# A change to a kernel

A Trainium2 kernel in raw Bass. Each change is traced through the code before it is run; then its result is given, and at the end why.

## The inputs

From the reference program:

~~~python
D_MODEL = 1024
BATCH = 1
SEQ = 256
DEPTH = 1
DEC_BATCH = 8
DEC_SEQ = 1
PAST_LEN = 2048
PAGE_SIZE = 128
MLA_HEADS = 8
Q_LORA = 256
KV_LORA = 128
QK_NOPE = 128
QK_ROPE = 64
V_HEAD = 128
ROPE_THETA = 10000.0
ATTN_SCALE = (QK_NOPE + QK_ROPE) ** -0.5
Q_BLOCK = 128
GLA_HEADS = 4
GLA_DK = 128
GLA_DV = 256
GLA_RANK = 16
GLA_TAU = 16.0
GLA_CHUNK = 64
N_MEM = 256
MEM_HEADS = 4
MEM_HEAD_DIM = 128
N_EXPERTS = 32
TOP_K = 4
D_FF = 1024
SWIGLU_LIMIT = 7.0
SWIGLU_ALPHA = 1.702
EPS = 1e-6
MLA_V_WIDTH = MLA_HEADS * V_HEAD
GLA_K_WIDTH = GLA_HEADS * GLA_DK
GLA_V_WIDTH = GLA_HEADS * GLA_DV
MEM_WIDTH = MEM_HEADS * MEM_HEAD_DIM
IN_SPLITS = (Q_LORA, KV_LORA, QK_ROPE, GLA_K_WIDTH, GLA_K_WIDTH, GLA_V_WIDTH, GLA_V_WIDTH, GLA_RANK, D_MODEL, D_MODEL)
D_IN = Q_LORA + KV_LORA + QK_ROPE + 2 * GLA_K_WIDTH + 2 * GLA_V_WIDTH + GLA_RANK + 2 * D_MODEL
kernel_name = "hybrid_mla_gla_moe_decode_step"
~~~

The reference program's inputs, by name, type and shape:

~~~text
x_prompt: float32 [1, 256, 1024]
x_sample: float32 [8, 1, 1024]
cache_kv_latent: float32 [1, 160, 128, 128]
cache_k_rope: float32 [1, 160, 128, 64]
state_gla: float32 [1, 8, 4, 128, 256]
cache_mem_k: float32 [1, 8, 256, 4, 128]
cache_mem_v: float32 [1, 8, 256, 4, 128]
page_table: int32 [8, 16]
mem_prompt: float32 [1, 256, 1024]
g_attn: float32 [1, 1024]
w_in: float32 [1, 1024, 5584]
g_q: float32 [1, 256]
g_kv: float32 [1, 128]
w_uq: float32 [1, 256, 1536]
w_uk: float32 [1, 128, 8, 128]
w_uv: float32 [1, 128, 8, 128]
w_a2: float32 [1, 16, 512]
b_a: float32 [1, 512]
g_gla: float32 [1, 256]
w_o_mla: float32 [1, 1024, 1024]
w_o_gla: float32 [1, 1024, 1024]
w_out: float32 [1, 1024, 1024]
g_mem: float32 [1, 1024]
w_mk: float32 [1, 1024, 512]
w_mv: float32 [1, 1024, 512]
g_cross: float32 [1, 1024]
w_mq: float32 [1, 1024, 512]
w_mo: float32 [1, 512, 1024]
g_ffn: float32 [1, 1024]
w_router: float32 [1, 1024, 32]
b_router: float32 [1, 32]
w_gate_up: float32 [1, 32, 1024, 2048]
b_gate_up: float32 [1, 32, 2048]
w_down: float32 [1, 32, 1024, 1024]
b_down: float32 [1, 32, 1024]
g_final: float32 [1024]
~~~

## The kernel

This version passes the check below. Parts that the changes do not touch are left out, as marked.

~~~python
from contextlib import ExitStack
import numpy as np
import concourse.bass as bass
from concourse import mybir
ALU = mybir.AluOpType
ACT = mybir.ActivationFunctionType
F32 = mybir.dt.float32
I32 = mybir.dt.int32
U32 = mybir.dt.uint32
AX = mybir.AxisListType.X
P = 128
D = 1024
KC = D // P
PROMPT, SAMPLE = 256, 8
T = PROMPT + SAMPLE
TILES = [(0, 128), (128, 128), (256, 8)]
H_MLA, NOPE, ROPE, LORA = 8, 128, 64, 128
H_GLA, DK, DV, CH = 4, 128, 256, 64
NCH = PROMPT // CH
H_MEM, NMEM = 4, 256
NE, TOPK, DFF = 32, 4, 1024
CAP = 64
SEATS = CAP - SAMPLE
MAX_PASS = -(-PROMPT // SEATS)
# ... lines 25 to 41 left out
N_CONST = sum(n for _, n in CONSTS.values())
KEPT = CONSTS["before"][0] + CONSTS["before"][1]
A_NORMED, A_TABLE = 19840, 19840 + KC * T
# ... lines 45 to 86 left out
LIN = (["cq0", "cq1", "ckv", "kr", "rotk", "mk0"]
# ... lines 88 to 96 left out
       + [f"mq{h}" for h in range(4)] + ["xs", "xh0", "xh1", "xpv0", "xpv1", "xh2", "xpick", "xh3"]
       + [f"mo{c}" for c in range(8)] + ["lg", "lt0", "lt1", "lt2", "rk"])
LI = {n: i for i, n in enumerate(LIN)}
NORM_CHUNKS = {3: 2, 4: 1, 1: 1}
BY_CHUNK = ()
TURN = (["gains0", "gains1", "uk0", "uk1"] + [f"m{c}" for c in range(8)]
# ... lines 103 to 105 left out
        + [f"xk{b}_{g}" for b in range(8) for g in range(2)] + ["xp0", "xp1", "xst", "xp2", "xp3"]
        + ["cwt"])
TI = {n: i for i, n in enumerate(TURN)}
# ... lines 109 to 111 left out
RI = {n: i for i, (n, _) in enumerate(RING)}
# ... lines 113 to 120 left out
def build(nc, ins, outs, consts, gains):
    (x_prompt, x_sample, cache_lat, cache_rope, state_gla, mem_k_in, mem_v_in, page_table, mem_prompt, w_in,
# ... lines 123 to 126 left out
    with ctx:
        sems = {}
        def S(name):
            if name not in sems:
                sems[name] = ctx.enter_context(nc.semaphore("s_" + name))
            return sems[name]
        def sb(name, n, dt=F32, p=P):
            return ctx.enter_context(nc.sbuf_tensor(name, [p, n], dt))
        B = [ctx.enter_context(nc.psum_tensor(f"bank{i}", [P, 512], F32)) for i in range(8)]
        TURN_BANKS, SCORE_BANK = [B[5], B[6]], B[7]
        SCORE_BANKS = [B[7], B[4]]
# ... lines 138 to 142 left out
        A = sb("arena", ARENA)
        normed = A[:, A_NORMED:A_NORMED + KC * T]
        table = A[:, A_TABLE:A_TABLE + N_CONST - KEPT]
        whole = sb("npass", 4, I32)
        def con(name, p=P):
            o, n = CONSTS[name]
            return C[0:p, o:o + n] if o < KEPT else table[0:p, o - KEPT:o - KEPT + n]
        ident, ones = con("ident"), con("ones")
# ... lines 151 to 155 left out
        def view(o, n, b=None):
            v = A[:, o:o + n]
            return v if b is None else v.rearrange("p (a b) -> p a b", b=b)
        X = ring[:, 4 * SLOT:6 * SLOT]
        def xview(o, n, b=None):
            v = X[:, o:o + n]
            return v if b is None else v.rearrange("p (a b) -> p a b", b=b)
        h_T = resid[:].rearrange("p (c t) -> p c t", t=T)
        n_T = normed.rearrange("p (c t) -> p c t", t=T)
# ... lines 165 to 170 stand in the diff
            v = view(o[0], n, b)
            o[0] += n
            return v
        cq, ckvT, krT, rotk = small(2 * T, T), small(T), small(T), small(T)
        rstd = small(T, T)
        past_max = small(4, 2)
        past_bias, past_sum, past_own, past_inv = (small(2) for _ in range(4))
# ... lines 178 to 182 left out
        KTl, KTr = [view(a, 1024) for a in KEYS_LATENT], [view(a, 512) for a in KEYS_ROPE]
# ... lines 184 to 186 left out
        ukT = view(7328, 1024)
        mk_tok = [view(7328 + 512 * i, 512) for i in range(2)]
        own_lat, own_rope = (view(18480 + 256 * i, 256).rearrange("p (b k) -> p b k", k=32) for i in range(2))
        copies = view(1024, 512)
        own_rows = view(19248, 256, 128)
        pages = view(19504, 24)
# ... lines 193 to 195 left out
        PAST_BANKS = [B[4], B[5], B[6], B[7]]
        exps = view(19728, 4)
        w_r, w_ga, w_a2_sb = view(A_SMALL, 256), view(A_SMALL + 256, 128), A[0:16, A_SMALL + 384:A_SMALL + 896]
        ga = A[0:16, 18816:18816 + T]
        b_r = sb("b_router_sb", NE)
        def lin_bank(name):
            return B[LI[name] % 4]
        def turn_bank(name):
            return B[7] if name == "cwt" else TURN_BANKS[TI[name] % 2]
# ... lines 205 to 208 left out
        def lin_done(eng, name):
            eng.wait_ge(S("product_out"), LI[name] + 1)
# ... lines 211 to 220 left out
        x_tok = xview(0, 3072, D)
        m_tok = xview(3072, 2048, D)
        memT = xview(6144, 2048, NMEM)
        gain_rows = view(4160 + 512, 128)
        wuk = view(10496, 1024)
        X_BANK = [B[i] for i in (0, 1, 2, 3, 7, 4, 5, 6)]
        row_sums = view(14806, 5)
        square_junk = [view(a, 1024) for a in (8384, 9408, 16432, 17456, 11520)]
# ... lines 229 to 236 left out
        gqT, gkT = view(15408, 1056, T), view(15408 + 1056, 1056, T)
        gla, gb = view(2048, 1056, T), view(2048 + 1056, 1056, T)
        gvT = big5
        q_pairs, q_turned = view(6272, 4 * T, T), view(11552, 4 * T, T)
        ge, gtmp = view(17520, 1056, T), xview(4096, 1056, T)
        states = view(2048, 4096).rearrange("p (h c v) -> p h c v", h=H_GLA, c=NCH)
        q_wide = view(18816, 1024).rearrange("p (h b k) -> p h b k", h=H_GLA, k=32)
        o_smp = xview(5152, 256)
        st_buf = [view(2048 + 1024 * i, 1024, DV) for i in range(4)]
# ... lines 246 to 248 left out
        vs_tok, ks_tok, row_mask = view(A_SMALL + 256, 512), A[0:64, 14816:15072], view(15072, 32)
        k_rows = slot(3)[0:64, 0:2048].rearrange("p (b n) -> p b n", b=SAMPLE)
        def row_parts(name):
# ... lines 252 to 254 left out
            if name == "ks":
                return [(ks_tok[32 * g:32 * g + SAMPLE, :], SAMPLE, (256 * g, 256 * g + 256)) for g in range(2)]
# ... lines 257 to 260 left out
            return [(vs_tok[32 * g:32 * g + SAMPLE, :], SAMPLE, (0, 512))]
        o_tok = view(12608, 2048, D)
# ... lines 263 to 266 left out
        qx, xo = view(4160, 1056, T), view(4160 + 1056, 1056, T)
        Kx = view(11520, 8192).rearrange("p (b t n) -> p b t n", b=8, t=2)
        KxT = [view(10496 + 1024 * b, 1024, NMEM) for b in range(8)]
        Vx = [xview(1024 * b, 1024, 512) for b in range(8)]
        xq_wide = view(8384, 1024)
        xov = [view(9408 + 512 * i, 512) for i in range(2)]
        xatt = [view(6272 + 512 * i, 512, NMEM) for i in range(2)]
        xattT = [view(7296 + 512 * i, 512, PROMPT) for i in range(2)]
        xs, xsT = view(2048, 256), view(2304, 256, P)
        xshift, xsum, xinv = (view(2560 + 16 * i, 10) for i in range(3))
        hn_tok = view(4160, 3072, D)
        mo_ = [7232]
        def moe_buf(n, b=None):
            v = view(mo_[0], n, b)
# ... lines 281 to 297 left out
        y_rows = moe_buf(1024)
# ... lines 299 to 306 left out
        y_tok = view(4160, 3072, D)
        g_rows, y_junk, y_mean = slot(8)[:, 0:D], slot(9)[:, 0:3072].rearrange("p (i n) -> p i n", n=512), slot(8)[:, D:D + 16]
        Y_BANK = [[B[0], B[1]], [B[2], B[5]], [B[6], B[7]]]
        ROWS = [(tt, g) for g in range(2) for tt in range(3)]
        def row_bank(i):
            return B[5 + i % 3]
        def hn_part(i):
            tt, g = ROWS[i]
            n = TILES[tt][1]
            src = row_bank(i)[0:n, :].rearrange("t (p k) -> t k p", k=KC)
            return hn_tok[0:n, tt, :].rearrange("t (k p) -> t k p", k=KC)[:, :, 64 * g:64 * g + 64], src
# ... lines 318 to 320 left out
        def _(sp):
# ... lines 322 to 325 left out
                     "uv": (w_uv[0].rearrange("r h v -> r (h v)")[:, None, :], 1, 1024),
                     "gq": (w_cols(w_in, C_GQ, 512), 8, 512), "gk": (w_cols(w_in, C_GK, 512), 8, 512),
                     "mq": (w_cols(w_mq, 0, 512), 8, 512), "mo": (w_cols(w_mo, 0, 1024), 4, 1024)}
            for half in range(2):
                for name, w, at in (("gv", w_in, C_GV), ("gg", w_in, C_GG), ("zm", w_in, C_ZM), ("zg", w_in, C_ZG),
                                    ("om", w_o_mla, 0), ("og", w_o_gla, 0), ("wo", w_out, 0)):
# ... lines 332 to 340 stand in the diff
                elif before_in_slot(n):
                    lin_full(sp, RING[before_in_slot(n)[-1]][1])
                src, nk, cols = trunk[name]
                sp.dma_start(into(RING_SLOT[n], nk, cols), src).then_inc(S(f"slot{RING_SLOT[n]}_loaded"), 16)
                if name == "in_a":
                    sp.dma_start(m_tok, mem_prompt[0].rearrange("(t p) d -> p t d", p=P)).then_inc(S("mem_loaded"), 16)
                    sp.dma_start(table, consts[:, KEPT:]).then_inc(S("const_loaded"), 16)
                    sp.dma_start(wuk, w_uk[0].rearrange("r h n -> r (h n)")).then_inc(S("uk_loaded"), 16)
            def load_expert(n, rows, used=None):
                if used is not None:
                    sp.wait_ge(S(f"slot{n}_used"), used)
                sp.dma_start(slot(n).rearrange("p (c n) -> p c n", n=rows.shape[-1]), rows).then_inc(S(f"slot{n}_loaded"), 16)
            def gate_up_of(e, j):
                if isinstance(e, int):
                    return w_gate_up[0, e].rearrange("(p c) n -> p c n", p=P)[:, 2 * j:2 * j + 2, :]
                return w_gate_up[0, bass.ds(e, 1)].rearrange("o (p c) n -> p (o c) n", p=P)[:, 2 * j:2 * j + 2, :]
# ... lines 357 to 360 left out
            def load_gate_up(e, odd, used, first=0, last=4):
                for j in range(first, last):
                    load_expert(GATE_UP_SLOT[j][odd], gate_up_of(e, j), used)
            def load_down(e, used):
                for h in range(2):
                    load_expert(DOWN_SLOT[h], down_of(e, h), used)
            def loads_of_pass(p):
# ... lines 368 to 370 left out
                with sp.Fori(1, NE // 4) as q:
# ... lines 372 to 377 left out
                with sp.Fori(NE // 4, NE // 2 - 2) as q:
# ... lines 379 to 387 left out
                load_expert(DOWN_SLOT[0], down_of(NE - 2, 0), p * N_DOWN + NE - 2)
                load_gate_up(2 * q + 3, 1, p * (NE // 2) + q + 1, 2, 4)
                load_expert(DOWN_SLOT[1], down_of(NE - 2, 1), p * N_DOWN + NE - 2)
                for i, n in enumerate(LAST_DOWN_SLOT):
                    sp.wait_ge(S(f"slot{n}_used"), p * (NE // 2 + 1) + NE // 2)
                    sp.dma_start(slot(n)[:, 0:2 * D].rearrange("p (c n) -> p c n", n=D), down_of(NE - 1, i // 2)[:, 2 * (i % 2):2 * (i % 2) + 2, :])\
                        .then_inc(S(f"slot{n}_loaded"), 16)
            last_reader = {RING_SLOT[n]: reader for n, (_, reader) in enumerate(RING)}
            lin_full(sp, last_reader[3])
            load_expert(3, gate_up_of(0, 0))
            lin_full(sp, last_reader[1])
            load_expert(1, gate_up_of(0, 1))
            lin_full(sp, last_reader[2])
            load_expert(2, gate_up_of(0, 2))
            lin_full(sp, "xs")
            load_expert(6, gate_up_of(0, 3))
# ... lines 404 to 414 stand in the diff
                load_expert(DOWN_SLOT[h], down_of(0, h))
            loads_of_pass(0)
            sp.wait_ge(S("npass"), 1)
            npass = sp.value_load(whole[0:1, 0:1], min_val=1, max_val=MAX_PASS)
            with sp.If(npass > 1):
                with sp.Fori(1, npass) as p:
# ... lines 421 to 424 left out
            sp.wait_ge(S(f"slot{DOWN_SLOT[0]}_used"), npass * N_DOWN)
            r = GAINS["g_final"]
            sp.dma_start(g_rows, gains[r:r + KC, :].rearrange("(o c) p -> o (c p)", o=1).to_broadcast([P, D])).then_inc(S("g_rows"), 16)
            for tt, (t0, n) in enumerate(TILES):
                dst = y_prompt[0, t0:t0 + n, :] if tt < 2 else y_sample[:, 0, :]
                sp.wait_ge(S("y_rows_out"), tt + 1)
                if tt == 2:
                    sp.wait_ge(S("rstd"), 10)
                sp.dma_start(dst, y_tok[0:n, tt, :]).then_inc(S("y_stored"), 16)
            sp.wait_ge(S("y_stored"), 48)
        @block.gpsimd
        def _(pool):
            pool.dma_start(pages[0:16, 0:8].bitcast(I32), page_table.rearrange("b j -> j b"), allow_slow_non_contiguous=True)\
                .then_inc(S("pages_loaded"), 16)
            pool.wait_ge(S("x_loaded"), 48)
# ... lines 440 to 456 left out
            for n in range(16):
# ... lines 458 to 460 left out
                if n == 7:
                    turned(pool, "ckvt")
                    turned(pool, "krt")
                    for tt, (t0, m) in enumerate(TILES):
                        dl = o_lat_p[0, 0, t0:t0 + m, :] if tt < 2 else o_lat_s[0, :, 0, :]
                        dr = o_rope_p[0, 0, t0:t0 + m, :] if tt < 2 else o_rope_s[0, :, 0, :]
                        pool.dma_start(dl, ckv_tok[0:m, tt, :]).then_inc(S("stored"), 16)
                        pool.dma_start(dr, kr_tok[0:m, tt, :]).then_inc(S("stored"), 16)
            for n in range(16):
# ... lines 470 to 474 left out
                if n == 3:
# ... lines 476 to 479 left out
                    pool.dma_start(o_memv_p[0, 0].rearrange("(t p) h d -> p t (h d)", p=P), memv).then_inc(S("stored"), 16)
# ... lines 481 to 502 left out
            pool.wait_ge(S("y_rows"), 4)
            pool.dma_start(y_rows[0:32, :], b_down[0]).then_inc(S("b_down"), 16)
            for j in range(4):
                pool.dma_start(b_gu[32 * j:32 * j + 32, :], b_gate_up[0, :, 512 * j:512 * j + 512]).then_inc(S("b_gate_up"), 16)
            pool.wait_ge(S("stored"), 16 * 7)
# ... lines 508 to 510 left out
        def _(pe):
# ... lines 512 to 517 left out
            def lin(name, parts, width, m=P):
                open_bank(name)
                for j, (l, r) in enumerate(parts):
                    mm = nc.tensor.matmul(lin_bank(name)[0:m, 0:width], l, r, start=(j == 0), stop=(j == len(parts) - 1))
                mm.then_inc(S("product_full"), 1)
            def turn(name, parts):
# ... lines 524 to 528 left out
                for at, src in parts:
                    k, m = src.shape[0], src.shape[-1]
                    r = src.base_partition()
                    mm = nc.tensor.transpose(turn_bank(name)[0:m, at:at + k], src, ident[r:r + k, r:r + k])
                mm.then_inc(S("turn_full"), 1)
            def norm(k, src, nchunk, width, groups=1):
                pe.wait_ge(S("squares"), squares_before(k) + 1)
                for g in range(groups):
                    for c in range(nchunk):
                        mm = nc.tensor.matmul(B[4 + g][:, 0:width], ones, src[:, (g * nchunk + c) * width:(g * nchunk + c + 1) * width],
                                              start=(c == 0), stop=(c == nchunk - 1))
                mm.then_inc(S("square_sums"), 1)
            def norm_chunk(k, c, width=T):
                pe.wait_ge(S("squares"), squares_before(k) + c + 1)
                mm = nc.tensor.matmul(B[4][:, 0:width], ones, squares[:, c * width:(c + 1) * width], start=(c == 0), stop=(c == KC - 1))
                if c == KC - 1:
                    mm.then_inc(S("square_sums"), 1)
            def w(name, nk, cols):
                return slot(RING_SLOT[RI[name]])[:, 0:nk * cols].rearrange("p (c n) -> p c n", c=nk)
            def project(names, ring_name, nk, cols, rhs, width=T, m=P, first=0):
                w_ready(pe, ring_name)
                for j, name in enumerate(names):
                    a = first + m * j
                    open_bank(name)
                    for k in range(nk):
# ... lines 554 to 563 stand in the diff
                    turned(pe, f"gains{c - 6}")
                for tt, (t0, n) in enumerate(TILES):
                    mm = nc.tensor.transpose(X_BANK[c][:, t0:t0 + n], x_tok[0:n, tt, c * P:(c + 1) * P], ident[0:n, 0:n])
                mm.then_inc(S("x_turned"), 1)
            def input_product(name, a, m):
                pe.wait_ge(S("x_copied"), LI[name] + 1)
# ... lines 570 to 583 left out
            for tt, (t0, n) in enumerate(TILES):
                mm = nc.tensor.matmul(B[4][:, t0:t0 + n], row_sums[0:n, tt:tt + 1].to_broadcast([n, P]), ident[0:n, 0:n], start=True, stop=True)
            mm.then_inc(S("square_sums"), 1)
# ... lines 587 to 593 left out
            norm(3, squares, 2, T)
# ... lines 595 to 604 left out
            for h in range(H_MLA):
                lin(f"qn{h}", [(w("uq", 2, 1536)[:, k, 192 * h:192 * h + 128], cq[:, k, :]) for k in range(2)], T)
                if h == 1:
                    norm(4, squares, 1, T)
# ... lines 609 to 617 left out
            turn("ckvt", [(128 * tt, ckvT[:, t0:t0 + n]) for tt, (t0, n) in enumerate(TILES)])
            pe.wait_ge(S("k_roped"), 1)
            turn("krt", [(64 * tt, krT[0:64, t0:t0 + n]) for tt, (t0, n) in enumerate(TILES)])
# ... lines 621 to 633 left out
            for c in range(4):
                nc.tensor.matmul(lin_bank("qb")[:, 64 * c:64 * c + 64], copies[:, P * c:P * c + P], big4[:, :, PROMPT:T], start=True, stop=True)
                mm = nc.tensor.matmul(lin_bank("qb")[:, 256 + 32 * c:288 + 32 * c], copies[:, P * c:P * c + P], q_pairs[:, :, PROMPT:T],
# ... lines 637 to 639 left out
            for g in range(2):
                lin(f"own{g}", [(v[:, 4 * g:4 * g + 4, :].rearrange("p b k -> p (b k)"), ones[:, 0:1]) for v in (own_lat, own_rope)], 1)
# ... lines 642 to 785 left out
            def chunk_scores(tt):
                pe.wait_ge(S("gla_qk"), 1)
                open_bank(f"A{tt}")
                for h in range(H_GLA):
                    for odd in range(2):
                        t0 = P * tt + CH * odd
                        mm = nc.tensor.matmul(lin_bank(f"A{tt}")[CH * odd:CH * odd + CH, CH * h:CH * h + CH], gkT[:, h, t0:t0 + CH],
                                              gqT[:, h, t0:t0 + CH], start=True, stop=True)
# ... lines 794 to 824 left out
            for j in range(2):
                mm = nc.tensor.matmul(lin_bank("spick")[:, 32 * j:32 * j + 32], o_smp[:, 128 * j:128 * j + 128],
                                      ident.rearrange("p (h k) -> p h k", k=32)[:, :, 0:8], start=True, stop=True)
# ... lines 828 to 862 left out
            for c in range(KC):
                project([f"wo{c}"], f"wo{c // 4}", 8, 512, mla_out, first=128 * (c % 4))
                pe.wait_ge(S(f"memory{c}"), 16)
                for g in range(2):
                    turn(f"xk{c}_{g}", [(NMEM * i + P * t, Kx[:, c, t, P * (2 * g + i):P * (2 * g + i) + P]) for i in range(2) for t in range(2)])
            w_ready(pe, "mq")
            for h in range(4):
                open_bank(f"mq{h}")
                for k in range(KC):
                    if h == 0:
                        pe.wait_ge(S("gained"), k + 1)
                    mm = nc.tensor.matmul(lin_bank(f"mq{h}")[:, 0:T], w("mq", 8, 512)[:, k, P * h:P * h + P], n_T[:, k, :],
# ... lines 875 to 881 stand in the diff
                for qb in range(2):
                    mm = nc.tensor.matmul(SCORE_BANKS[h % 2][:, NMEM * qb:NMEM * qb + NMEM], qx[:, h, P * qb:P * qb + P], memk[:, h, :],
                                          start=True, stop=True)
                mm.then_inc(S("x_scores"), 1)
            def probs_turned(h):
                pe.wait_ge(S("x_probs"), h + 1)
                turn(f"xp{h}", [(PROMPT * j + P * qb, xatt[h % 2][:, qb, P * j:P * j + P]) for j in range(2) for qb in range(2)])
            def memory_values(h):
                turned(pe, f"xp{h}")
                lin(f"xh{h}", [(memv[:, j, P * h:P * h + P], xattT[h % 2][:, j, :]) for j in range(2)], PROMPT)
# ... lines 892 to 933 left out
            for g in range(2):
                for h in range(4):
                    mm = nc.tensor.matmul(lin_bank("xpick")[:, 16 * g:16 * g + 16].rearrange("p (j h) -> p h j", h=4)[:, h, :],
                                          xov[g][:, 128 * h:128 * h + 128], ident.rearrange("p (j k) -> p k j", k=32)[:, 4 * g + h, :],
# ... lines 938 to 942 left out
            for c in range(KC):
                open_bank(f"mo{c}")
                for k in range(4):
                    if c == 0 and k == 3:
                        lin_done(pe, "xh3")
# ... lines 948 to 950 left out
            def turn_row_tile(i):
                tt, g = ROWS[i]
                t0, n = TILES[tt]
                if i >= 3:
                    pe.wait_ge(S("rows_copied"), i - 2)
                for j in range(4):
                    mm = nc.tensor.transpose(row_bank(i)[0:n, 128 * j:128 * j + 128], n_T[:, 4 * g + j, t0:t0 + n], ident)
                mm.then_inc(S("rows_turned"), 1)
            def keep_clock(n):
                for _ in range(n):
                    nc.tensor.transpose(B[3][:, 0:P], ident, ident)
            open_bank("lg")
            for k in range(KC):
                pe.wait_ge(S("gained"), KC + k + 1)
                mm = nc.tensor.matmul(lin_bank("lg")[NE * (k % 4):NE * (k % 4) + NE, 0:T], w_r[:, NE * k:NE * k + NE], n_T[:, k, :], start=(k < 4), stop=(k >= 4))
# ... lines 966 to 972 stand in the diff
            for tt, (t0, n) in enumerate(TILES):
                lin(f"lt{tt}", [(rstd2[:, 0, t0:t0 + n], eyes[:, 0:NE])], NE, n)
            turned(pe, "xp2")
            turned(pe, "xp3")
            for i in range(6):
# ... lines 978 to 981 left out
            nc.tensor.matmul(ranks[:, 0:3 * NE], ones, take_wide[:, 0:3 * NE], start=True, stop=False)
            nc.tensor.matmul(ranks[:, 0:2 * NE], con("before"), take_wide[:, NE:3 * NE], start=False, stop=False)
            nc.tensor.matmul(ranks[:, 2 * NE:3 * NE], ones, take[:, 0, :], start=False, stop=True).then_inc(S("product_full"), 1)
            lin_done(pe, "lt2")
            def gather(half):
                for k in range(4):
                    a = P * (k + 4 * half)
                    for tt in range(2):
                        mm = nc.tensor.matmul(B[2 + 3 * half][:, P * k:P * k + P], hn_tok[:, tt, a:a + P], sel[:, tt, :], start=(tt == 0), stop=(tt == 1))
# ... lines 991 to 993 left out
            def gate_up_rows(first, last, e, p, q):
                for k in range(first, last):
# ... lines 996 to 998 left out
                    for i in range(4):
                        a = 2 * DFF * (k % 2) + 512 * i
                        mm = nc.tensor.matmul(B[i // 2][CAP * (i % 2):CAP * (i % 2) + CAP, :], xg[:, k, CAP * e:CAP * e + CAP],
# ... lines 1002 to 1004 left out
            def bias_rows(e):
                for q in range(4):
                    nc.tensor.matmul(B[q // 2][CAP * (q % 2):CAP * (q % 2) + CAP, :], pick_b[32 * q:32 * q + 32, e, :], b_gu[32 * q:32 * q + 32, :],
                                     start=True, stop=False)
            def turn_hidden(n):
                pe.wait_ge(S("hidden"), n + 1)
                for i in range(4):
                    mm = nc.tensor.transpose(B[3][:, 128 * i:128 * i + 128], up.rearrange("p (a c) -> p c a", c=4)[:, i, :], ident)
                mm.then_inc(S("hidden_turned"), 1)
            def down_product(k, weights):
                for half in range(2):
                    mm = nc.tensor.matmul(B[4][CAP * half:CAP * half + CAP, :], hT[:, k % 4, CAP * (k // 4):CAP * (k // 4) + CAP],
                                          weights[:, 512 * half:512 * half + 512], start=(k == 0), stop=(k == KC - 1))
                return mm
            def down_half(h, n, p, e):
                if h == 0:
                    pe.wait_ge(S("hT"), n + 1)
                    pe.wait_ge(S("y_rows"), 2 * n + 4)
# ... lines 1023 to 1030 left out
            def last_down_rows(n, p):
                pe.wait_ge(S("hT"), n + 1)
                pe.wait_ge(S("y_rows"), 2 * n + 4)
                for i, j in enumerate(LAST_DOWN_SLOT):
# ... lines 1035 to 1038 left out
            def scatter(m, first, last):
                pe.wait_ge(S("y_rows"), 4 * m + 4)
                pe.wait_ge(S("weights_copied"), m + 1)
                for c in range(first, last):
                    if c >= 3:
                        pe.wait_ge(S("added"), 8 * m + c - 2)
                    nc.tensor.matmul(B[5 + c % 3][:, 0:T], y_rows[:, 128 * c:128 * c + 128], wselT, start=True, stop=True)\
# ... lines 1046 to 1049 left out
            def expert_pair(q, p, first, last=False):
# ... lines 1051 to 1062 left out
                if first and isinstance(m, int):
                    pe.wait_ge(S("routed"), 1)
                    turn("cwt", [(t0, cw[0:n, tt, 0:32]) for tt, (t0, n) in enumerate(TILES)])
# ... lines 1066 to 1087 left out
            def turn_weights(m):
                pe.wait_ge(S("weighted"), m + 1)
                for tt, (t0, k) in enumerate(TILES):
                    mm = nc.tensor.transpose(B[6][:, t0:t0 + k], wsel[0:k, tt, :], ident[0:k, 0:k])
                mm.then_inc(S("weights_turned"), 1)
            def last_expert(q, p):
# ... lines 1094 to 1105 left out
                pe.wait_ge(S("weights_copied"), m + 2)
# ... lines 1107 to 1122 left out
            for k in range(KC):
                mm = nc.tensor.transpose(B[4][:, 64 + SAMPLE * k:64 + SAMPLE * k + SAMPLE], hn_tok[0:SAMPLE, 2, P * k:P * k + P], ident[0:SAMPLE, 0:SAMPLE])
            mm.then_inc(S("rows_turned"), 1)
            gather(1)
            def rows_of_residual(tt):
                t0, n = TILES[tt]
                for c in range(KC):
                    a = P * (c % 4)
                    nc.tensor.matmul(Y_BANK[tt][c // 4][0:n, a:a + P], h_T[:, c, t0:t0 + n], ident, start=(c % 4 == 0), stop=False,
                                     is_transpose=True)
            def add_to_rows(done):
                for tt, (t0, n) in enumerate(TILES):
                    for g in range(2):
                        mm = nc.tensor.matmul(Y_BANK[tt][g][0:n, :], wselT[:, t0:t0 + n], y_rows[:, 512 * g:512 * g + 512], start=False, stop=True)
                        if done:
                            mm.then_inc(S(done), 1)
            def experts(p):
                expert_pair(0, p, True)
                with pe.Fori(1, NE // 2 - 1) as q:
                    expert_pair(q, p, False)
# ... lines 1143 to 1148 stand in the diff
                    pe.wait_ge(S("weights_copied"), p * (NE // 2) + 1)
                    add_to_rows(None)
                    pe.wait_ge(S("selected"), p * (NE // 2) + 1)
                    pe.wait_ge(S("x_pair"), p * NE)
# ... lines 1153 to 1161 stand in the diff
            order = [0]
            steps = [0]
            def link(ins):
                steps[0] += 1
                ins.then_inc(S("act_step"), 1)
                act.wait_ge(S("act_step"), steps[0])
            def out(name, dst, func=ACT.Copy, m=P, width=T, src=None, **kw):
# ... lines 1169 to 1171 left out
                nc.scalar.activation(dst, lin_bank(name)[0:m, 0:width] if src is None else src, func, **kw).then_inc(S("product_out"), 1)
# ... lines 1173 to 1175 left out
            def turn_out(name, parts):
                assert TI[name] % 2 == 1, name
                act.wait_ge(S("turn_full"), TI[name] + 1)
                for dst, m, (a, b) in parts:
                    ins = nc.scalar.copy(dst, turn_bank(name)[0:m, a:b])
                ins.then_inc(S("turned_by_act"), 1)
# ... lines 1182 to 1187 stand in the diff
                act.wait_ge(S("x_turned"), c + 1)
                nc.scalar.activation(n_T[:, c, :], X_BANK[c][:, 0:T], ACT.Copy, scale=gT[:, GAINS["g_attn"] + c:GAINS["g_attn"] + c + 1])\
                    .then_inc(S("x_gained"), 1)
            def square_rows(i, src, n):
                nc.scalar.activation(square_junk[i][0:n, :], src, ACT.Square, scale=float(D ** -0.5), accum_out=row_sums[0:n, i:i + 1])\
                    .then_inc(S("token_sums"), 1)
            def root_of_rows(k, parts):
                act.wait_ge(S("inverse"), k)
                for cols, n in parts:
                    ins = nc.scalar.activation(row_sums[0:n, cols], row_sums[0:n, cols], ACT.Sqrt)
                ins.then_inc(S("rstd"), 1)
            act.wait_ge(S("x_loaded"), 48)
            for tt, (_, n) in enumerate(TILES):
                square_rows(tt, x_tok[0:n, tt, :], n)
            root_of_rows(1, [(slice(0, 2), P), (slice(2, 3), SAMPLE)])
# ... lines 1203 to 1238 left out
            def probs_out(g):
                for c in range(4):
                    if TI[f"P{g}_{c}"] % 2:
                        turn_out(f"P{g}_{c}", [(past[:, g, 512 * c:512 * c + 512], P, (0, 512))])
# ... lines 1243 to 1268 left out
            def decay_step(u):
# ... lines 1270 to 1279 left out
                if u == 7:
                    nc.scalar.activation(ge[:, :, PROMPT:T], gla[:, :, PROMPT:T], ACT.Exp, scale=1.0 / 16).then_inc(S("decays"), 1)
# ... lines 1282 to 1284 left out
                if u == 9:
                    nc.scalar.activation(gb[:, :, 0:PROMPT], gb[:, :, 0:PROMPT], ACT.Exp, scale=-1.0 / 16).then_inc(S("k_factors"), 1)
# ... lines 1287 to 1299 left out
            for h in range(8):
# ... lines 1301 to 1310 left out
                for name in AT_UNIT.get(h, []):
# ... lines 1312 to 1318 left out
                    else:
                        out(name, big2[:, :, PROMPT + 4 * i:PROMPT + 4 * i + 4],
                            src=lin_bank(name)[:, 0:32].rearrange("p (j h) -> p h j", j=4))
# ... lines 1322 to 1333 left out
            link(nc.scalar.activation(gla_scale[:, 8:9], gla_scale[:, 8:9], ACT.Sqrt))
            nc.scalar.activation(o_smp, SCORE_BANK[:, 0:DV], ACT.Copy, scale=gla_scale[:, 8:9]).then_inc(S("o_sample"), 1)
            for n in range(8):
# ... lines 1337 to 1341 left out
                out(f"kv{n}", states[:, h, odd:4:2, :], src=lin_bank(f"kv{n}")[:].rearrange("p (c v) -> p c v", c=2))
            out("gg7", silu_gg[:, 7, :], ACT.Silu)
            act.wait_ge(S("gla_qk"), 1)
            out("spick", gla_out.rearrange("p (h j) t -> p j h t", j=2)[:, :, :, PROMPT:T],
                src=lin_bank("spick")[:, 0:64].rearrange("p (j h b) -> p j h b", j=2, h=H_GLA))
# ... lines 1347 to 1355 left out
            nc.scalar.activation(gla_scale[:, 0:8], gla_scale[:, 0:8], ACT.Sqrt).then_inc(S("gla_root"), 1)
            for c in range(KC):
                out(f"zm{c}", sig_zm[:, c, :], ACT.Sigmoid)
                if c == 3:
                    for h in range(H_GLA):
                        if TI[f"gt{h}"] % 2:
                            act.wait_ge(S("turn_full"), TI[f"gt{h}"] + 1)
                            for j in range(2):
                                ins = nc.scalar.activation(gla_out[:, 2 * h + j, 0:PROMPT], turn_bank(f"gt{h}")[:, DV * j:DV * j + DV], ACT.Copy,
# ... lines 1365 to 1373 left out
            for c in range(KC):
# ... lines 1375 to 1377 left out
                for g in range(2):
                    if TI[f"xk{c}_{g}"] % 2:
                        turn_out(f"xk{c}_{g}", [(KxT[c].rearrange("p a b -> p (a b)")[:, 512 * g:512 * g + 512], P, (0, 512))])
# ... lines 1381 to 1384 left out
            def memory_exp(h):
                act.wait_ge(S("x_shifted"), h + 1)
                for qb in range(2):
                    ins = nc.scalar.activation(xatt[h % 2][:, qb, :], SCORE_BANKS[h % 2][:, NMEM * qb:NMEM * qb + NMEM], ACT.Exp,
                                               bias=xshift[:, 2 * h + qb:2 * h + qb + 1], accum_out=xsum[:, 2 * h + qb:2 * h + qb + 1])
# ... lines 1390 to 1393 left out
            def memory_out(h):
                out(f"xh{h}", xo[:, h, 0:PROMPT], width=PROMPT)
# ... lines 1396 to 1398 left out
            out("xs", xs, ACT.Exp, width=NMEM, bias=xshift[:, 8:9], accum_out=xsum[:, 8:9])
# ... lines 1400 to 1406 left out
            memory_out(1)
            act.wait_ge(S("x_sample_inverse"), 1)
            for g in range(2):
                out(f"xpv{g}", xov[g], width=512, scale=xinv[:, 8:9])
            probs_out(2)
            probs_out(3)
# ... lines 1413 to 1419 stand in the diff
                tt = ROWS[i][0]
                nc.scalar.activation(dst, src, ACT.Copy, scale=rstd_tok[0:TILES[tt][1], tt:tt + 1]).then_inc(S("rows_copied"), 1)
            for c in range(KC):
                out(f"mo{c}", big4[:, c, :])
                if c:
                    gain(c - 1, 1, "g_ffn")
            gain(KC - 1, 1, "g_ffn")
            act.wait_ge(S("inverse"), 6)
            nc.scalar.activation(rstd_tok[:, 0:2], rstd_tok[:, 0:2], ACT.Sqrt)
            nc.scalar.activation(rstd_tok[0:SAMPLE, 2:3], rstd_tok[0:SAMPLE, 2:3], ACT.Sqrt).then_inc(S("rstd"), 1)
# ... lines 1430 to 1438 left out
            def gathered(g):
                for half in range(2):
                    act.wait_ge(S("gathered"), 2 * g + half + 1)
                    nc.scalar.copy(xg[:, 4 * half:4 * half + 4, :].rearrange("p k (e c) -> p k e c", e=2)[:, :, :, 0:SEATS],
                                   B[2 + 3 * half][:].rearrange("p (k e c) -> p k e c", k=4, e=2)[:, :, :, 0:SEATS]).then_inc(S("x_pair"), 1)
                    if half == 0 and isinstance(g, int) and g == 0:
                        act.wait_ge(S("rows_turned"), 7)
                        for e in range(2):
                            ins = nc.scalar.copy(xg.rearrange("p k (e c) -> p k e c", e=2)[:, :, e, SEATS:CAP],
                                                 B[4][:, 64:64 + SAMPLE * KC].rearrange("p (k s) -> p k s", k=KC))
                        ins.then_inc(S("rows_copied"), 1)
            def hidden_out(n):
                act.wait_ge(S("hidden_turned"), n + 1)
                nc.scalar.copy(hT.rearrange("p a b -> p (a b)"), B[3][:]).then_inc(S("hT"), 1)
# ... lines 1453 to 1455 left out
            def down_out(p, e, odd):
# ... lines 1457 to 1460 left out
                for half in range(1 if isinstance(e, int) and e == NE - 1 else 2):
                    nc.scalar.copy(y_rows[CAP * odd:CAP * odd + CAP, 512 * half:512 * half + 512], B[4][CAP * half:CAP * half + CAP, :])\
                        .then_inc(S("y_rows"), 1)
            def expert_pair(q, p, first, last=False):
# ... lines 1465 to 1476 left out
                nc.scalar.copy(wselT, B[6][:, 0:T]).then_inc(S("weights_copied"), 1)
# ... lines 1478 to 1489 left out
            act.wait_ge(S("npass"), 1)
            npass = act.value_load(whole[0:1, 0:1], min_val=1, max_val=MAX_PASS)
            with act.If(npass > 1):
                with act.Fori(1, npass) as p:
                    experts(p)
            nc.scalar.activation(y_mean[:, 15:16], rstd_tok[:, 0:1], ACT.Sqrt)
            def squares_of_rows(tt, g):
                i, n = 2 * tt + g, TILES[tt][1]
                act.wait_ge(S("sum_rows"), i + 1)
                nc.scalar.activation(y_junk[0:n, i, :], Y_BANK[tt][g][0:n, :], ACT.Square, scale=float(D ** -0.5),
                                     accum_out=y_mean[0:n, i:i + 1]).then_inc(S("sum_squared"), 1)
            def root_of_rows(tt):
                n = TILES[tt][1]
                act.wait_ge(S("inverse"), 7 + tt)
                nc.scalar.activation(y_mean[0:n, 6 + tt:7 + tt], y_mean[0:n, 6 + tt:7 + tt], ACT.Sqrt).then_inc(S("rstd"), 1)
# ... lines 1505 to 1514 left out
            nc.scalar.activation(y_tok[0:SAMPLE, 2, 0:512], y_tok[0:SAMPLE, 2, 0:512], ACT.Copy, scale=y_mean[0:SAMPLE, 8:9]).then_inc(S("rstd"), 1)
            assert order[0] == len(LIN)
        @block.vector
        def _(dve):
            V = nc.vector
            steps = [0]
            def link(ins):
                steps[0] += 1
                ins.then_inc(S("dve_step"), 1)
                dve.wait_ge(S("dve_step"), steps[0])
# ... lines 1525 to 1530 left out
            def square(src, dst):
                V.tensor_tensor(dst, src, src, ALU.mult).then_inc(S("squares"), 1)
            def square_chunk(src, c, width):
                V.tensor_tensor(squares[:, c * width:(c + 1) * width], src, src, ALU.mult).then_inc(S("squares"), 1)
            def scale_by_rms(k, src, dst, gain, nchunk, width, dim, rs, groups=1):
                dve.wait_ge(S("square_sums"), k - 1)
# ... lines 1537 to 1548 left out
            def inverse_of_squares(k, dim, rs):
                dve.wait_ge(S("square_sums"), k - 1)
# ... lines 1551 to 1565 left out
            for c in range(KC):
                dve.wait_ge(S("x_gained"), c + 1)
                V.tensor_copy(h_T[:, c, :], X_BANK[c][:, 0:T]).then_inc(S("x_copied"), 1)
# ... lines 1569 to 1580 left out
            dve.wait_ge(S("square_sums"), 1)
# ... lines 1582 to 1631 left out
            for odd in range(2):
                half = slice(64 * odd, 64 * odd + 64)
                V.tensor_tensor(own_rope[half, :, odd:8:2], q_pairs[half, :, PROMPT:T].rearrange("p j b -> p b j"),
                                bc(krT[half, PROMPT:T, None], [64, 8, 4]), ALU.mult).then_inc(S("q_sample"), 1)
# ... lines 1636 to 1705 left out
            def recurrence_step(u):
# ... lines 1707 to 1709 left out
                if u in (4, 5):
                    for h in (2 * u - 8, 2 * u - 7):
                        V.tensor_tensor_scan(gb[:, h, 0:PROMPT], con("carry"), gla[:, h, 0:PROMPT], 0.0, ALU.mult, ALU.add).then_inc(S("cumulated"), 1)
# ... lines 1713 to 1735 left out
                if u == 15:
                    link(V.memset(q_wide, 0.0))
                    V.tensor_copy(q_wide.rearrange("p h b k -> p h (b k)")[:, :, 0:256:33], gqT[:, :, PROMPT:T]).then_inc(S("q_wide"), 1)
# ... lines 1739 to 1758 left out
            for b in range(8):
                st = st_buf[b % 4]
                t = PROMPT + b
                dve.wait_ge(S(f"state_in{b % 4}"), 16 * (b // 4 + 1))
                dve.wait_ge(S("kv_sample"), b + 1)
                for h in range(4):
                    ins = V.scalar_tensor_tensor(out=st[:, h, :], in0=st[:, h, :], scalar=ge[:, h, t:t + 1],
                                                 in1=B[5 + h // 2][:, DV * (h % 2):DV * (h % 2) + DV], op0=ALU.mult, op1=ALU.add)
# ... lines 1767 to 1793 left out
            for j in range(2):
                smp = gla_out.rearrange("p (h j) t -> p j h t", j=2)[:, j, :, PROMPT:T]
                gate_smp = silu_gg.rearrange("p (h j) t -> p j h t", j=2)[:, j, :, PROMPT:T]
                V.scalar_tensor_tensor(out=smp, in0=smp, scalar=gT[:, GAINS["g_gla"] + j:GAINS["g_gla"] + j + 1], in1=gate_smp,
                                       op0=ALU.mult, op1=ALU.mult)
            for h in range(H_GLA):
                if TI[f"gt{h}"] % 2 == 0:
                    dve.wait_ge(S("turn_full"), TI[f"gt{h}"] + 1)
                    for j in range(2):
                        ins = V.scalar_tensor_tensor(out=gla_out[:, 2 * h + j, 0:PROMPT], in0=turn_bank(f"gt{h}")[:, DV * j:DV * j + DV],
                                                     scalar=gT[:, GAINS["g_gla"] + j:GAINS["g_gla"] + j + 1],
                                                     in1=silu_gg[:, 2 * h + j, 0:PROMPT], op0=ALU.mult, op1=ALU.mult)
                    ins.then_inc(S("turned_by_dve"), 1)
                else:
                    turned(dve, f"gt{h}")
                    V.tensor_tensor(gla_out[:, 2 * h:2 * h + 2, 0:PROMPT], gla_out[:, 2 * h:2 * h + 2, 0:PROMPT],
                                    silu_gg[:, 2 * h:2 * h + 2, 0:PROMPT], ALU.mult).then_inc(S("gla_gated"), 1)
# ... lines 1811 to 1813 left out
                lin_done(dve, f"og{c}")
                link(V.tensor_tensor(big2[:, c, :], big2[:, c, :], sig_zg[:, c, :], ALU.mult))
                V.tensor_tensor(mla_out[:, c, :], mla_out[:, c, :], big2[:, c, :], ALU.add).then_inc(S("merged"), 1)
            residuals = [0]
            def add_to_residual(parts_of, between=None):
                for c in range(KC):
# ... lines 1820 to 1826 stand in the diff
                        if c < KC - 1:
                            link(ins)
                        else:
                            ins.then_inc(S("squares"), 1)
                    if between is not None:
                        between(c)
            def evacuated(name, src):
                def part(c):
                    lin_done(dve, f"{name}{c}")
                    return src[:, c, :]
                return part
            dve.wait_ge(S("state_p_out"), 16)
            def keys_turned(c):
                for g in range(2):
                    if TI[f"xk{c}_{g}"] % 2 == 0:
                        turn_out(f"xk{c}_{g}", [(flat(KxT[c])[:, 512 * g:512 * g + 512], P, (0, 512))])
# ... lines 1843 to 1851 left out
            for g in range(2):
                wide = xq_wide[:, 512 * g:512 * g + 512].rearrange("p (j x) -> p j x", j=4)[:, :, 4 * g:4 * g + 100:33]
                V.tensor_copy(wide, qx[:, :, PROMPT + 4 * g:PROMPT + 4 * g + 4].rearrange("p h j -> p j h")).then_inc(S("x_wide"), 1)
# ... lines 1855 to 1858 left out
            def memory_probs(h):
                dve.wait_ge(S("x_exped"), h + 1)
                link(V.reciprocal(xinv[:, 2 * h:2 * h + 2], xsum[:, 2 * h:2 * h + 2]))
                for qb in range(2):
                    ins = V.tensor_scalar(xatt[h % 2][:, qb, :], xatt[h % 2][:, qb, :], xinv[:, 2 * h + qb:2 * h + qb + 1], None, ALU.mult)
# ... lines 1864 to 1878 left out
            V.reciprocal(xinv[:, 8:9], xsum[:, 8:9]).then_inc(S("x_sample_inverse"), 1)
# ... lines 1880 to 1891 left out
            V.memset(y_rows, 0.0).then_inc(S("y_rows"), 4)
            V.memset(logits, LOW)
            link(V.memset(unpicked, LOW))
            link(V.tensor_reduce(eyes[:, 0:NE], ident.rearrange("p (j e) -> p e j", j=4), AX, ALU.add))
# ... lines 1896 to 1899 left out
            dve.wait_ge(S("square_sums"), 5)
            V.tensor_scalar(rstd_tok[:, 0:2], B[4][:, 0:2], 1.0 / D, EPS, ALU.mult, ALU.add)
            link(V.tensor_scalar(rstd_tok[0:SAMPLE, 2:3], B[4][0:SAMPLE, 2:3], 1.0 / D, EPS, ALU.mult, ALU.add))
            V.reciprocal(rstd_tok[:, 0:2], rstd_tok[:, 0:2])
            V.reciprocal(rstd_tok[0:SAMPLE, 2:3], rstd_tok[0:SAMPLE, 2:3]).then_inc(S("inverse"), 1)
            dve.wait_ge(S("rstd"), 6)
            for tt, (_, n) in enumerate(TILES):
# ... lines 1907 to 1917 left out
            V.memset(wselT, 0.0).then_inc(S("weights_copied"), 1)
# ... lines 1919 to 1950 left out
            V.tensor_copy(whole[0:1, 0:1], cnts[0:1, 31 + MAX_PASS:32 + MAX_PASS]).then_inc(S("npass"), 1)
            def add_scattered(m, first, last):
                for c in range(first, last):
                    dve.wait_ge(S("scattered"), 8 * m + c + 1)
                    V.tensor_tensor(h_T[:, c, :], h_T[:, c, :], B[5 + c % 3][:, 0:T], ALU.add).then_inc(S("added"), 1)
            def hidden(n, p, q, odd):
                dve.wait_ge(S(f"slot{GATE_UP_SLOT[3][odd]}_used"), p * (NE // 2 + 1 - odd) + q + 1)
                V.tensor_scalar(gate, B[0][:], 7.0, None, ALU.min).then_inc(S("gate"), 1)
                V.tensor_scalar(up, B[1][:], 7.0, -7.0, ALU.min, ALU.max).then_inc(S("up_clipped"), 1)
# ... lines 1960 to 1984 left out
            def experts(p):
# ... lines 1986 to 1990 left out
                V.tensor_copy(y_rows[CAP:2 * CAP, 512:1024], B[4][CAP:2 * CAP, :]).then_inc(S("y_rows"), 1)
            experts(0)
            dve.wait_ge(S("npass"), 1)
            npass = dve.value_load(whole[0:1, 0:1], min_val=1, max_val=MAX_PASS)
# ... lines 1995 to 2029 left out
def kernel(**inputs):
# ... lines 2031 to 2041 left out
    table = constants()
# ... lines 2043 to 2048 left out
~~~

## The check

Each version is built for the chip and then run in the instruction-level simulator with its race detector on. The run must end, and the outputs must be finite and agree with the reference within bounds. A version can fail by a data race, a semaphore race, a deadlock, NaN or inf, wrong values, a read of memory that it has not written, or a refusal by the build. The simulator fills memory that was never written with NaN and refuses most reads of bytes that still belong to an earlier tile. The race detector takes semaphore waits and drains, with what follows from them, as order. Queue order serves between TensorE's matmuls and transposes, except in the row-tile case below; on another engine it does not order a compute instruction's write after an earlier compute instruction's read, whatever the distance. It also counts as data races, when nothing orders them, two engines on one PSUM bank and 32-partition quadrant, reads included; two matmuls from different row tiles of one tiling mode into one bank and quadrant; and two Pool instructions in which different Q7 cores both read or both write the same 16 partitions, the cores being counted from each operand's start partition. A wait on an engine's compute instruction covers its earlier compute instructions. Most reads of SBUF or PSUM bytes last written under another tensor's name are refused, padding included.

## Change 1, to the kernel above

~~~diff
--- before.py
+++ after.py
@@ -165,6 +165,7 @@
         memk = view(0, 1024, NMEM)
         memv = view(1024, 1024, 512)
         squares = view(2048, 2112)
+        row_squares = [view(A_TABLE + T * i, T) for i in range(2)]
         big2, big3, big4, big5 = (view(4160 + 2112 * i, 2112, T) for i in range(4))
         o = [12608]
         def small(n, b=None):
@@ -332,9 +333,7 @@
                     trunk[f"{name}{half}"] = (w_cols(w, at + 512 * half, 512), 8, 512)
             sp.dma_start(C[:], consts[:, 0:KEPT]).then_inc(S("units_loaded"), 16)
             sp.dma_start(gain_rows[0:N_GAINS, :], gains).then_inc(S("gains_loaded"), 16)
-            for tt, (t0, n) in enumerate(TILES):
-                src = x_prompt[0, t0:t0 + n, :] if tt < 2 else x_sample[:, 0, :]
-                sp.dma_start(x_tok[0:n, tt, :], src).then_inc(S("x_loaded"), 16)
+            sp.dma_start(x_tok[:, 0, :], x_prompt[0, 0:P, :]).then_inc(S("x_loaded"), 16)
             for n, (name, _) in enumerate(RING):
                 if name == "zm0":
                     sp.wait_ge(S("kv_sample"), 8)
@@ -404,11 +403,11 @@
             lin_full(sp, "xpv1")
             load_expert(4, gate_up_of(1, 0))
             load_expert(5, gate_up_of(1, 1))
+            lin_done(sp, "xh3")
+            sp.wait_ge(S("stored"), 16 * 7)
+            load_expert(7, gate_up_of(1, 3))
             lin_full(sp, last_reader[0])
             load_expert(0, gate_up_of(1, 2))
-            sp.wait_ge(S("square_sums"), 5)
-            sp.wait_ge(S("stored"), 16 * 7)
-            load_expert(7, gate_up_of(1, 3))
             lin_full(sp, "lg")
             sp.wait_ge(S("rows_turned"), 6)
             for h in range(2):
@@ -554,10 +553,17 @@
                         mm = nc.tensor.matmul(lin_bank(name)[0:m, 0:width], w(ring_name, nk, cols)[:, k, a:a + m], rhs[:, k, 0:width],
                                               start=(k == 0), stop=(k == nk - 1))
                     mm.then_inc(S("product_full"), 1)
+            def zero_products(n):
+                zeros = own_lat.rearrange("p b k -> p (b k)")
+                for _ in range(n):
+                    nc.tensor.matmul(X_BANK[3][:, 0:P], zeros[:, 0:P], zeros[:, P:2 * P], start=True, stop=True)
+            pe.wait_ge(S("dve_step"), 1)
+            zero_products(5)
             pe.wait_ge(S("units_loaded"), 16)
             pe.wait_ge(S("gains_loaded"), 16)
             turn("gains0", [(0, gain_rows[0:32, :])])
             turn("gains1", [(0, gain_rows[32:N_GAINS, :])])
+            zero_products(5)
             pe.wait_ge(S("x_loaded"), 48)
             for c in range(KC):
                 if c >= 6:
@@ -875,7 +881,7 @@
                                           start=(k == 0), stop=(k == KC - 1))
                 mm.then_inc(S("product_full"), 1)
                 if h == 0:
-                    norm(5, squares, 1, T)
+                    norm(5, row_squares[0], 1, T)
             def memory_scores(h):
                 if h >= 2:
                     pe.wait_ge(S("x_exped"), h - 1)
@@ -966,7 +972,7 @@
             mm.then_inc(S("product_full"), 1)
             pe.wait_ge(S("squares"), squares_before(6) + 1)
             for tt, (t0, n) in enumerate(TILES):
-                mm = nc.tensor.matmul(B[4][0:n, tt:tt + 1], squares[:, t0:t0 + n], ones[:, 0:1], start=True, stop=True)
+                mm = nc.tensor.matmul(B[4][0:n, tt:tt + 1], row_squares[0][:, t0:t0 + n], ones[:, 0:1], start=True, stop=True)
             mm.then_inc(S("square_sums"), 1)
             lin_done(pe, LIN[LI["lt0"] - 4])
             lin_done(pe, "lg")
@@ -1143,6 +1149,10 @@
                 expert_pair(NE // 2 - 1, p, False, True)
             experts(0)
             npass = pe.value_load(whole[0:1, 0:1], min_val=1, max_val=MAX_PASS)
+            with pe.If(npass < 2):
+                pe.wait_ge(S("y_rows"), 2 * NE + 4)
+                pe.wait_ge(S("weights_copied"), NE // 2 + 1)
+                add_to_rows("sum_rows")
             with pe.If(npass > 1):
                 with pe.Fori(1, npass) as p:
                     pe.wait_ge(S("y_rows"), p * (2 * NE) + 4)
@@ -1153,9 +1163,9 @@
                     gather(0)
                     gather(1)
                     experts(p)
-            pe.wait_ge(S("y_rows"), npass * (2 * NE) + 4)
-            pe.wait_ge(S("weights_copied"), npass * (NE // 2) + 1)
-            add_to_rows("sum_rows")
+                pe.wait_ge(S("y_rows"), npass * (2 * NE) + 4)
+                pe.wait_ge(S("weights_copied"), npass * (NE // 2) + 1)
+                add_to_rows("sum_rows")
             assert order == [len(LIN), len(TURN)]
         @block.scalar
         def _(act):
@@ -1182,6 +1192,8 @@
             def root(k, dst):
                 act.wait_ge(S("inverse"), k)
                 nc.scalar.activation(dst, dst, ACT.Sqrt).then_inc(S("rstd"), 1)
+            act.dma_start(x_tok[:, 1, :], x_prompt[0, P:PROMPT, :]).then_inc(S("x_loaded"), 16)
+            act.dma_start(x_tok[0:SAMPLE, 2, :], x_sample[:, 0, :]).then_inc(S("x_loaded"), 16)
             turn_out("gains1", [(gT[:, 32:N_GAINS], P, (0, N_GAINS - 32))])
             turned(act, "gains0")
             for c in range(KC):
@@ -1413,7 +1425,7 @@
             memory_out(2)
             out("xpick", xo[:, :, PROMPT:T], src=lin_bank("xpick")[:, 0:32].rearrange("p (b h) -> p h b", b=8))
             memory_out(3)
-            nc.scalar.activation(xsum[:, 9:10], xinv[:, 8:9], ACT.Sqrt)
+            nc.scalar.activation(table[:, 2 * T:2 * T + 1], ident[:, 0:1], ACT.Sqrt)
             def row_tile_out(i):
                 act.wait_ge(S("rows_turned"), i + 1)
                 dst, src = hn_part(i)
@@ -1820,7 +1832,7 @@
                     residuals[0] += 1
                     V.tensor_tensor(h_T[:, c, :], h_T[:, c, :], parts_of(c), ALU.add).then_inc(S("resid_added"), 1)
                     dve.wait_ge(S("resid_added"), residuals[0])
-                    total, part = squares[:, 0:T], squares[:, T:2 * T]
+                    total, part = row_squares
                     link(V.tensor_tensor(part if c else total, h_T[:, c, :], h_T[:, c, :], ALU.mult))
                     if c:
                         ins = V.tensor_tensor(total, total, part, ALU.add)
~~~

### Trace

1. The hunks in order.
 - `row_squares`: two views of T = 264 columns at A_TABLE, over the start of `table`.
 - SP loads only the first token tile. ACT loads tiles 1 and 2. All three count on `x_loaded`.
 - The load of slot 7 moves ahead of the slot 0 load. Its wait on `square_sums` 5 becomes `lin_done(sp, "xh3")`.
 - PE gains `zero_products`, which reads `own_lat` and writes B[3], behind `dve_step` ≥ 1.
 - `norm(5)` and the token sums of norm 6 read `row_squares[0]`.
 - PE's tail is split over `If(npass < 2)` and `If(npass > 1)`.
 - The ACT `Sqrt` warm-up reads `ident` and writes `table` column 2T.
 - The residual squares of DVE move to `row_squares`.

2. Addresses. A_TABLE = 19840 + 8·264 = 21952. `row_squares[0]` is columns 21952..22215 and `row_squares[1]` is 22216..22479; the ACT cell is 22480. `normed` ends at 21951, so n_T is not touched. `Kx` ends at 11520 + 8192 = 19712, so it is not touched. All are views of the tensor "arena", so the name of the bytes does not change. Whether `table` is at least 529 columns wide rests on CONSTS, which is left out.

3. Are constants in `table` still needed when DVE writes the squares? `KEPT` ends after "before", and `con("before")` is what the router ranks read, so it lives in C. `ident` and `ones` are read right through the router, `ident` also in the experts, and both must be kept too. The printed `con("carry")` is read in `recurrence_step`, before any merge or residual. No printed read of a table constant follows the wo residual. The left-out lines of the memory attention cannot be excluded, but nothing printed points to one.

4. The squares, by hand. At c=0, `total` takes h_T² by a linked multiply. At c=1, `part` takes h_T² (linked), then total += part (linked). At c=7 the add increments `squares`. `norm(5, row_squares[0], 1, T)` slices `src[:, 0:264]`, which fits, and it waits on `squares`. For the second residual, DVE overwrites `total`. Could PE still read it for norm 5? The gained n_T needs the root, which needs `inverse`, which needs `square_sums`, and the mq products use it; DVE itself waits on that sum before inverting. The overwrite comes after that, so the write after read is ordered.

5. Norm 6: `row_squares[0][:, t0:t0+n]` is [128,128], [128,128], [128,8], against `ones[:, 0:1]`. The output is B[4][0:n, tt], as before. PE waits on `squares` first. The shapes hold.

6. Slot 7. Which bytes did `square_sums` 5 protect? The old `squares[:, 0:2T]` was at 2048..2575, and xsum and xinv are at 2576 and 2592. Both look to be in the area that slot 7 overwrites, beside memk and memv (its base is left out). The squares have moved away. Remaining users:
 - memk is read by the score matmuls. They precede the probabilities and `xh3`.
 - memv is last read by `xh3`'s matmul. `product_out` for xh3 comes from the ACT copy that waits on that product.
 - xs, xsT and the sample columns are last used by `xpv` or before it, and `xpv` is earlier in LIN.
 - `memory_probs(3)` on DVE reads xinv, and `xp3` and `xh3` hang on its result.
 - The old warm-up read xinv and wrote xsum[:, 9:10] after `memory_out(3)`. It would have raced with this load, but the diff moves it to `ident` and `table`.
 - The store of the memory values is behind `stored` ≥ 112, kept as it was.
 The load is therefore ordered after every printed access.

7. Does the new order of SP waits form a cycle? `xh3` needs the ring's mq slot and the memory rows, not slot 0's expert load. The wait for `last_reader[0]` comes later and is unchanged. Each slot has its own `loaded` semaphore, so swapping the two loads confuses no count.

8. The down loads, which may cover the top of the arena, no longer have `square_sums` 5 ahead of them. They wait on lin_full "lg" and `rows_turned` 6. On PE the norm 6 matmuls stand between "lg" and the row turns, so `rows_turned` 6 covers their reads of `row_squares[0]`. DVE's writes precede those through `squares`. The ACT write of column 22480 precedes the ACT gains, which PE awaited as `gained`. The suspicion closes at `sp.wait_ge(S("rows_turned"), 6)`.

9. Input loads. SP's `x_tok[:, 0, :]` is +16, ACT's two are +16 each, sum 48. Every printed wait is for 48, the full total, so a partial count from mixed DMAs cannot pass; the failure that the Trainium skill's page on DMA describes for shared semaphores is that of a wait below the total. ACT may issue DMAs. The shapes are 128 rows, 128 rows and 8 rows. ACT issues them before its first wait, so PE's wait is met.

10. `zero_products`. `own_lat` is 18480..18735. `square_junk[3]` ends at 18480, so it does not touch it. lhsT [128,128], rhs [128,128] and output [128,128] are legal. Who writes `own_lat`? DVE later fills only some columns of such a padded view (`own_rope[half, :, odd:8:2]`), and `own0` and `own1` together sum it all, so a memset must exist. The lines at DVE's start are left out; PE's wait takes the first `link` as that memset and as independent of PE. If the first link stood before that memset, this would be a read of unwritten bytes; if it stood behind `gains0`, a deadlock. No printed line shows either.

11. B[3] afterwards: the x transposes for c=3 overwrite it from the same engine with operands that start at partition 0 like those of the zero matmuls, and ACT reads it behind `x_turned`. The second five zero matmuls have no other reader of B[3] beside them. DVE's later writes to `own_lat` follow PE products that are issued after these matmuls and waited for, so no write after read is open.

12. The tail. For npass = 1: 2·32+4 = 68 and 16+1 = 17, the old values. For npass = 2: `If(npass < 2)` is skipped, the loop runs p=1, and the final waits of 132 and 33 stand inside the second block, after the `Fori`. Exactly one branch runs, so `sum_rows` rises by 6 either way. The accumulation with start=False onto the residual rows is unchanged. `order` is not changed by `add_to_rows`, so the assert holds. The branch needs only npass, loaded just above.

13. Weighing. The riskiest new accesses are the zero matmuls' read of `own_lat`, closed by `pe.wait_ge(S("dve_step"), 1)` if the first linked instruction is its memset, and the squares over `table`, closed by the split at KEPT and by `rows_turned` 6 before the down loads. The early slot 7 load is closed by `lin_done(sp, "xh3")` with the relocated warm-up. No printed line yields a failure, so a pass is forecast, with some doubt left for the left-out constant list and DVE start.

Verdict before the run: it passes the check (chance of passing: 80 in 100).

### Result

The version passed the check. It also gave the right result on a Trainium2 chip.

## Why change 1 passed

A near version failed with a data race:

~~~text
RaceCondition: Single-core race (core 0)
WRITE(arena) without proper synchronization with prior op READ(arena) which is Activation instruction #270, but this WRITE is only synchronized with Activation instructions through #269. The current op is SDMA packets on HWDGE queue of SP (qSPDynamicHW) engines 0,1,2,3,4,5,6,7,8,9,10,11,12,13,14,15 (#35 on engine 0).
Prior Instruction I-5111 : ACT Activation out=[dt.float32@arena_set+2585:[[25640, 128], [1, 1]]] in=[dt.float32@arena_set+2600:[[25640, 128], [1, 1]], 0, 1, 0] func=ActivationFunctionType.Sqrt 
[cut]
~~~

From that version to this one:

~~~diff
--- before.py
+++ after.py
@@ -1426,5 +1426,5 @@
             out("xpick", xo[:, :, PROMPT:T], src=lin_bank("xpick")[:, 0:32].rearrange("p (b h) -> p h b", b=8))
             memory_out(3)
-            nc.scalar.activation(xsum[:, 9:10], xinv[:, 8:9], ACT.Sqrt)
+            nc.scalar.activation(table[:, 2 * T:2 * T + 1], ident[:, 0:1], ACT.Sqrt)
             def row_tile_out(i):
                 act.wait_ge(S("rows_turned"), i + 1)
~~~

The most fragile place is the earlier load of slot 7. It used to wait on `square_sums` 5. PE raises that after the "lg" matmuls, which wait for ACT's second-round `gained`, so it also covered the `Sqrt` warm-up before those gains.

The new wait, `lin_done(sp, "xh3")`, reaches ACT only through `memory_out(3)`. The warm-up is the next printed ACT instruction.

In the near version it was `nc.scalar.activation(xsum[:, 9:10], xinv[:, 8:9], ACT.Sqrt)`. xsum starts at 2576 and xinv at 2592, so it writes 2585 and reads 2600, the message's two addresses. The message has SP's DMA write ordered only through Activation #269, while the reader is #270. That the DMA is slot 7's load is likely, since the slot base is left out.

This version has `nc.scalar.activation(table[:, 2 * T:2 * T + 1], ident[:, 0:1], ACT.Sqrt)`, which writes column 22480 and reads the kept constants. The squares have left 2048 too, for `row_squares` at 21952 to 22479. The remaining users printed lie before `xh3`, and `stored` ≥ 112 is kept.

The rule comes from the check and the message: a wait on an engine's compute instruction covers its earlier compute instructions, not the next.

The trace in hindsight. Step 6 decided it. It noted that the old warm-up read xinv, wrote `xsum[:, 9:10]` and "would have raced with this load", and that the diff moves it. The near version's message confirms this with 2585 and 2600. One link in step 4 is false: it says that the gained n_T needs the root. In the printed PE code the `mq0` products wait for `gained` up to 8 before `norm(5, row_squares[0], 1, T)` is issued, so those gains cannot depend on the sum of norm 5. The order it concludes rests on its other ground, the wait of DVE on that sum before it inverts.

Recounted: A_TABLE 21952, the new cell 22480, waits of 68 and 17 for one pass, 132 and 33 for two, and six `sum_rows` either way.

Steps 2, 3, 6 and 10 rested on left-out lines: the table width, later readers of table constants, slot 7's base, and the first linked DVE instruction as the clear of `own_lat`. The pass makes a harmful answer to these unlikely, but the lines remain unprinted. Which `npass` branch ran is not shown, so the other counts as not run.

To carry over. When a load into reused SBUF moves behind an earlier wait, list each engine's instructions between the new wait's source and the old one's, including throwaway ones such as an activation warm-up, and check their operand addresses against the loaded slot.
